# A change to a kernel

A Trainium2 kernel in Tile for eight cores. Each change is traced through the code before it is run; then its result is given, and at the end why.

## The inputs

From the reference program:

~~~python
D_MODEL = 1024
BATCH = 1
SEQ = 1024
DEPTH = 1
N_BRANCH = 4
MIX = D_MODEL // 4
ML_HEADS = 4
ML_DH = MIX // ML_HEADS
ML_CHUNK = 64
GLA_HEADS = 4
GLA_DH = MIX // GLA_HEADS
GLA_RANK = 16
GLA_TAU = 16.0
GLA_CHUNK = 16
CONF_WIDTH = 31
SC_WIDTH = 3
FFN_WIDTH = 3
FFN_HIDDEN = ((8 * D_MODEL // 3 + 255) // 256) * 256
EPS = 1e-6
IN_SPLITS = (
    ("ml_q", MIX), ("ml_k", MIX), ("ml_v", MIX), ("ml_o", MIX),
    ("ml_i", ML_HEADS), ("ml_f", ML_HEADS),
    ("gla_q", MIX), ("gla_k", MIX), ("gla_v", MIX), ("gla_r", MIX), ("gla_a", GLA_RANK),
    ("conf", 2 * MIX),
    ("sc", 3 * MIX),
    ("gate", N_BRANCH * D_MODEL),
)
IN_WIDTH = sum(w for _, w in IN_SPLITS)
kernel_name = "hybrid_gated_mlstm_gla_conformer_shortconv_block"
_drawn_inputs = setup_float32
def setup_float32(seed: int = 0) -> dict:
    key = jax.random.key(0)
    keys = list(jax.random.split(key, 40))
    def nrm(shape, scale):
        return jax.random.normal(keys.pop(), shape, jnp.float32) * scale
    L = DEPTH
    D = D_MODEL
    return {
        "x": nrm((BATCH, SEQ, D), 1.0),
        "c": nrm((BATCH, D), 1.0),
        "ada_w": nrm((L, D, 6 * D), 0.5 * D ** -0.5),
        "ada_b": nrm((L, 6 * D), 0.02),
        "tm_pre_g": 1.0 + nrm((L, D), 0.05),
        "tm_post_g": 1.0 + nrm((L, D), 0.05),
        "cm_pre_g": 1.0 + nrm((L, D), 0.05),
        "cm_post_g": 1.0 + nrm((L, D), 0.05),
        "w_in": nrm((L, D, IN_WIDTH), D ** -0.5),
        "ml_i_bias": nrm((L, ML_HEADS), 0.1),
        "ml_f_bias": 3.0 + nrm((L, ML_HEADS), 0.5),
        "ml_norm_g": 1.0 + nrm((L, MIX), 0.05),
        "w_ml_out": nrm((L, MIX, D), MIX ** -0.5),
        "gla_w_a2": nrm((L, GLA_RANK, MIX), GLA_RANK ** -0.5),
        "gla_a_bias": nrm((L, MIX), 0.1),
        "gla_norm_g": 1.0 + nrm((L, MIX), 0.05),
        "w_gla_out": nrm((L, MIX, D), MIX ** -0.5),
        "conf_dw_w": nrm((L, CONF_WIDTH, MIX), CONF_WIDTH ** -0.5),
        "conf_dw_b": nrm((L, MIX), 0.02),
        "conf_ln_g": 1.0 + nrm((L, MIX), 0.05),
        "conf_ln_b": nrm((L, MIX), 0.02),
        "w_conf_out": nrm((L, MIX, D), MIX ** -0.5),
        "conf_out_b": nrm((L, D), 0.02),
        "sc_dw_w": nrm((L, SC_WIDTH, MIX), SC_WIDTH ** -0.5),
        "w_sc_out": nrm((L, MIX, D), MIX ** -0.5),
        "merge_gate_b": nrm((L, N_BRANCH * D), 0.02),
        "w_o": nrm((L, D, D), D ** -0.5),
        "ffn_w_up": nrm((L, D, 2 * FFN_HIDDEN), D ** -0.5),
        "ffn_dw_w": nrm((L, FFN_WIDTH, 2 * FFN_HIDDEN), FFN_WIDTH ** -0.5),
        "ffn_w_down": nrm((L, FFN_HIDDEN, D), FFN_HIDDEN ** -0.5),
    }
def setup_float32(seed=0):
    import zlib
    import numpy as np
    out = dict(_drawn_inputs(seed))
    spreads = {}
    factors = {'tm_post_g': 3.828,
     'cm_pre_g': 2.903,
     'cm_post_g': 3.894,
     'ml_i_bias': 64.0,
     'ml_norm_g': 8.0,
     'gla_a_bias': 8.0,
     'gla_norm_g': 8.0,
     'conf_dw_b': 8.0,
     'conf_ln_g': 8.0,
     'conf_ln_b': 40.845,
     'conf_out_b': 29.215,
     'merge_gate_b': 8.0}
    for name, (base, spread) in spreads.items():
        noise = np.random.default_rng([zlib.crc32(name.encode()), seed]).standard_normal(out[name].shape)
        drawn = base * np.exp(spread * noise) if base else spread * noise
        out[name] = __import__('jax').numpy.asarray(drawn.astype(out[name].dtype))
    for name, factor in factors.items():
        out[name] = (out[name] * factor).astype(out[name].dtype)
    return out
def setup_inputs():
    return {k: jnp.asarray(v).astype(jnp.bfloat16) for k, v in setup_float32(0).items()}
~~~

## The kernel

This version passes the check below. Parts that the changes do not touch are left out, as marked.

~~~python
import numpy as np
import ml_dtypes
import concourse.bass as bass
import concourse.tile as tile
from concourse import mybir
from concourse import replica_groups as rgm
from concourse.libnrt import PhysicalAddress
BF = mybir.dt.bfloat16
F = mybir.dt.float32
I16 = mybir.dt.int16
A = mybir.ActivationFunctionType
O = mybir.AluOpType
X = mybir.AxisListType.X
ds = bass.ds
G8 = [list(range(8))]
EPS = 1e-6
NEG = -1e30
HW = 384
def input_shard_spec():
    return {
        "x": (None, ("core_a", "core_b", "hbm"), None),
        "c": (None, ("core_a", "core_b", "hbm")),
        "ada_w": (None, ("core_a", "core_b", "hbm"), None),
    }
# ... lines 25 to 45 left out
def kernel(tc, ins, outs):
    nc = tc.nc
    V, S, P, T = nc.vector, nc.scalar, nc.gpsimd, nc.tensor
# ... lines 49 to 54 left out
    with tc.sbuf_pool(name="sb", bufs=1) as sb, tc.psum_pool(name="ps", bufs=1) as ps:
        def psum(shape, dt, tag, bufs, name):
            return ps.tile(shape, dt, tag=tag, bufs=bufs, name=name)
        def mm(shape, name, dt=F):
            return psum(shape, dt, "mm", 4, name)
        def sm(shape, name, dt=F):
            return psum(shape, dt, "sm", 4, name)
        def t_(shape, dt, name, **k):
            return sb.tile(shape, dt, name=name, **k)
        live = []
        cap_now = [3.3]
        def ld(out, in_, cost=0.0, q=None, cap=None):
            cap = cap or cap_now[0]
            d = (q or nc.sync).dma_start(out=out, in_=in_)
            if cost:
                tot = 0.0
                for prev, c_ in reversed(live):
                    tot += c_
                    if tot >= cap:
                        tc.add_manual_dep(d.ins, prev.ins.name,
# ... lines 75 to 79 left out
        def v128(name):
            return ins[name][0, :].rearrange("(r c) -> r c", c=128)
# ... lines 82 to 115 left out
        def load_w1(j, cap=None):
            for k in (0, 4):
                ld(w1[j][:, k:k + 4], w_in[:, k:k + 4, ds(offs[j], 128)], 0.75, cap=cap)
        def load_wg(b):
            for k in (0, 4):
                ld(wg[b][:, k:k + 4], w_in[:, k:k + 4, ds(pid * 128 + 3352 + 1024 * b, 128)], 0.75)
        def row(r0, n, src, q=None):
            ld(R3[r0:r0 + n, :], src, q=q)
# ... lines 124 to 158 left out
        def a2a(dst, src, pat="R p S f -> S p R f"):
            with tc.collective(replica_groups=G8, shared_outs=[dst], sems=1) as cc:
                inc = cc.remote_dma_broadcast_einops(dst, src, remote_sem=cc.sems[0], rearrange=pat)
                cc.wait_inc(cc.sems[0], inc, acquire=[dst])
        def ag(dst, src):
            with tc.collective(replica_groups=G8, shared_outs=[dst], sems=1) as cc:
                inc = cc.remote_dma_broadcast_einops(dst, src, remote_sem=cc.sems[0], repeat="R p f -> S p R f")
                cc.wait_inc(cc.sems[0], inc, acquire=[dst])
        ET = mybir.EngineType
        with tc.manual_schedule(engines={ET.PE, ET.Activation, ET.DVE, ET.Pool}):
# ... lines 169 to 192 left out
            def mod_mm(w, n, name):
                pm = sm([128, 32], "pm" + name)
                for i in range(n):
                    T.matmul(pm[:, i:i + 1], w[:, 128 * i:128 * i + 128], cs[:], start=True, stop=True)
                mine = t_([128, n], F, "mm" + name)
                V.tensor_copy(mine[:], pm[:, 0:n])
                ev = t_([128, 8, n], F, "me" + name)
                res = t_([128, n], F, "mr" + name)
                def fin(bias):
                    V.tensor_reduce(out=res[:], in_=ev[:].rearrange("p r i -> p i r"), axis=X, op=O.add)
                    V.tensor_tensor(out=res[:], in0=res[:], in1=bias, op=O.add)
                return res, ev, mine, fin
            px = [mm([128, 4, 128], "px", BF) for _ in range(2)]
            def px_tr(i):
                for k in range(4):
                    T.transpose(px[i][:, k, :], xs[:, 512 * i + 128 * k:512 * i + 128 * k + 128], ident)
# ... lines 209 to 212 left out
            def to_cols(R, n, name):
                v = t_([128, n], F, name)
                pv = sm([128, n], "pv", BF)
                T.transpose(pv[:], R[0:n, :], ident[0:n, 0:n])
                V.tensor_copy(v[:], pv[:])
                return v
# ... lines 219 to 279 left out
            def diag(eng, i0):
                eng.tensor_tensor(out=dg[:, i0:i0 + 4, :], in0=ident.unsqueeze(1).to_broadcast([128, 4, 128]),
                                  in1=cw[:, i0:i0 + 4].unsqueeze(2).to_broadcast([128, 4, 128]), op=O.mult)
            for i0 in range(0, 28, 4):
                diag(P, i0)
            def modulate(k):
                o = hT[:, k // 2, :, k % 2, :]
                V.tensor_scalar(out=o, in0=o, scalar1=G1[:, k:k + 1], scalar2=SH1[:, k:k + 1], op0=O.mult, op1=O.add)
# ... lines 288 to 313 left out
            NS = (8, 8, 6)
            def load_dn(j, tags, after=None):
                n = 8 // len(tags)
                w = [t_([128, n, 1024], BF, f"w_dn{j}{i}", tag=tag) for i, tag in enumerate(tags)]
                for s4 in range(NS[j]):
                    r0 = 256 * s4 + 128 * j if j < 2 else 2048 + 128 * s4
                    d_ = ld(w[s4 // n][:, s4 % n], dn_d[r0:r0 + 128, :], 0.8)
                    if after is not None:
                        tc.add_manual_dep(d_.ins, after.ins.name,
                                          mybir.DependencyInfo(mybir.DependencyClass.Sync, mybir.DependencyReason.DATA), reason="behind the exchange")
                w_dn[j] = (lambda M, s4, cols: w[s4 // n][0:M, s4 % n, cols])
            def proj(w, h, name, k0=0, k1=8, p_=None):
                p_ = p_ or mm([128, 512], name)
                for kt in range(k0, k1):
                    T.matmul(toks(p_), w[:, kt, :], hT[:, kt // 2, 4 * h:4 * h + 4, kt % 2, :], start=kt == 0, stop=kt == 7)
                return p_
            def toks(p_):
                return p_[:].rearrange("p (s t) -> p s t", s=4)
# ... lines 332 to 334 left out
            def gate(b, h, k0=0, k1=8, p_=None):
                p_ = p_ or mm([128, 8, 64], "p2")
                for kt in range(k0, k1):
                    T.matmul(p_[:], wg[b][:, kt, :], hT[:, kt // 2, :, kt % 2, tsl[h]], start=kt == 0, stop=kt == 7)
                return p_
            def gate_fin(b, h, p2):
                S.activation(gs[b][:, h], p2[:], A.Tanh, scale=0.5, bias=hv[:, b:b + 1])
            def gblock(bh, extra=None):
                dst = [gr[b][:, h] for b, h in bh] + ([extra[0][:]] if extra else [])
                with tc.collective(replica_groups=G8, shared_outs=dst, sems=len(dst)) as cc:
                    incs = [cc.remote_dma_broadcast_einops(dst[i], gs[b][:, h], remote_sem=cc.sems[i], rearrange="R p S f -> S p R f") for i, (b, h) in enumerate(bh)]
                    if extra:
                        incs.append(cc.remote_dma_broadcast_einops(dst[-1], extra[1][:], remote_sem=cc.sems[len(bh)], repeat="R p f -> S p R f"))
                    for i in range(len(dst)):
                        cc.wait_inc(cc.sems[i], incs[i], acquire=[dst[i]])
            def a2a_many(pairs):
                with tc.collective(replica_groups=G8, shared_outs=[d[:] for d, _, _ in pairs], sems=len(pairs)) as cc:
                    incs = []
                    for i, (d, s_, kind) in enumerate(pairs):
                        kw = {"rearrange": "R p S f -> S p R f"} if kind else {"repeat": "R p f -> S p R f"}
                        incs.append(cc.remote_dma_broadcast_einops(d[:], s_[:], remote_sem=cc.sems[i], **kw))
                    for i, (d, _, _) in enumerate(pairs):
                        cc.wait_inc(cc.sems[i], incs[i], acquire=[d[:]])
# ... lines 358 to 369 left out
            def ab_step(k0, k1, js=(0, 1)):
                for kt in range(k0, k1):
                    if 0 in js and kt in (2, 3):
                        modulate(kt)
                    for i in [2 * j + h for j in js for h in range(2)]:
                        proj(w1[i // 2], i % 2, "p1", kt, kt + 1, pAB[i])
# ... lines 376 to 385 left out
            sxx = t_([128, 128], F, "sxx")
            S.activation(sxx[:], pxx[:], A.Copy)
            V.tensor_tensor(out=lf, in0=mn, in1=ll, op=O.subtract)
            V.tensor_tensor_scan(bl, ones4[:, 0:128], lf, 0.0, O.mult, O.add)
# ... lines 390 to 395 left out
            V.tensor_copy(sA[:, 0:4, :], toks(pAB[0]))
            S.activation(sA[:, 4:8, :], toks(pAB[1]), A.Copy)
            v1 = t_([128, 48], F, "v1")
            pv1 = sm([128, 32], "pv1", BF)
# ... lines 400 to 406 left out
            for i in range(2):
                T.matmul(pla[:, i, :], wa2[:, 128 * i:128 * i + 128], a_sb[:], start=True, stop=True)
            ab_step(4, 8, (1,))
            la = t_([128, 5, 2, 128], F, "la")
            for i in range(2):
                S.activation(la[:, 0, i, :], pla[:, i, :], A.Abs, bias=v1[:, 36 + i:37 + i])
            S.activation(la[:, 2], la[:, 0], A.Exp, scale=-1.0)
            S.activation(la[:, 3], la[:, 2], A.Ln, bias=1.0)
            for i in range(2):
                V.tensor_scalar(out=la[:, 1, i, :], in0=pla[:, i, :], scalar1=v1[:, 36 + i:37 + i], scalar2=0.0, op0=O.add, op1=O.min)
            V.tensor_tensor(out=ml_, in0=bl, in1=cm, op=O.add)
            V.tensor_copy(sB[:, 0:4, :], toks(pAB[2]))
            S.activation(sB[:, 4:8, :], toks(pAB[3]), A.Copy)
            a2a_many([(rA, sA, 1), (rB, sB, 1)])
            sc4 = t_([4, 16], F, "sc4")
# ... lines 422 to 428 left out
            pE = sm([128, 4, 128], "pE")
            T.matmul(pE[:], ident, negm.unsqueeze(1).to_broadcast([128, 4, 128]), start=True, stop=False)
            for h in range(4):
                T.matmul(pE[:, h, :], ndexp[:, 128 * h:128 * h + 128], cm, start=False, stop=h == 3)
            p20 = proj(w1[2], 0, "p1")
            pS = sm([128, 24], "pS")
            T.matmul(pS[:, 12:16], zz, d4, start=True, stop=True)
            T.matmul(pS[:, 0:12], ones4[:, 0:128], sc4[:, 0:12], start=True, stop=True)
            bg4 = bg[:].rearrange("p a (i s) -> p a i s", i=4)
            D3 = t_([128, 2, 320], F, "D3", tag="hx")
# ... lines 439 to 442 left out
            def decay(i):
                n = 32 * (i + 1)
                V.tensor_tensor(out=D3[:, :, o3[i]:o3[i] + n], in0=bg[:, :, n - 1:n].to_broadcast([128, 2, n]), in1=bg[:, :, 0:n], op=O.subtract)
            decay(3)
            S.activation(EkB[:, :, 192:320], D3[:, :, 192:320], A.Exp, scale=1.0 / 16)
            V.tensor_copy(zc[:], pS[:, 12:16])
            V.tensor_copy(pay[:, 129:137], pS[:, 0:8])
# ... lines 450 to 452 left out
            PW = t_([128, 4, 128], BF, "PW")
            for h in range(4):
                S.activation(PW[:, h, :], pE[:, h, :], A.Exp, bias=zc[:, h:h + 1])
            S.activation(sC[:, 0:4, 32:160], toks(p20), A.Copy)
            S.activation(sC[:, 1:5, 0:32], toks(p20)[:, :, 96:128], A.Copy)
            V.tensor_scalar(out=qzm[0:64, :, 0, :], in0=rA[0:64, 0:2, :], scalar1=0.125, scalar2=None, op0=O.mult)
            V.tensor_scalar(out=qzm[64:128, :, 1, :], in0=rA[64:128, 0:2, :], scalar1=0.125, scalar2=None, op0=O.mult)
# ... lines 460 to 484 left out
            for i in (2, 1, 0):
                decay(i)
            S.activation(EqA[:], D1[:].rearrange("p a i s -> p a (i s)"), A.Exp, scale=1.0 / 16)
            S.activation(EkA[:], D1[:].rearrange("p a i s -> p a (i s)"), A.Exp, scale=-1.0 / 16)
            payb = pay[:].bitcast(BF)
            pm_ = payb[:, 0:130].rearrange("p (a e) -> p a e", a=2)
            pg_ = payb[:, 130:258].rearrange("p (a e) -> p a e", a=2)
            S.activation(sC[:, 4:8, 32:160], toks(p21), A.Copy)
            S.activation(sC[:, 5:8, 0:32], toks(p21)[:, 0:3, 96:128], A.Copy)
            p30 = gate(3, 0, 0, 4)
            pSt = sm([128, 2, 130], "pSt")
            for a in range(2):
                T.matmul(pSt[:, a, :], ktm[:, 128 * a:128 * a + 128], vw[:, 2 * a:2 * a + 2, :], start=True, stop=True)
            V.tensor_copy(pm_[0:64], pSt[0:64, :, 0:65])
            V.tensor_copy(pm_[64:128], pSt[64:128, :, 65:130])
# ... lines 500 to 510 left out
            for a in range(2):
                T.matmul(pSg[:, a, :], kdt[:, a, :], vtg[:, 128 * a:128 * a + 128], start=True, stop=True)
            V.tensor_copy(pg_[0:64], pSg[0:64, :, 0:64])
            S.activation(pg_[64:128], pSg[64:128, :, 64:128], A.Copy)
            st = t_([128, 8, 140], F, "st", tag="la")
            a2a_many([(rC, sC, 1), (st, pay, 0)])
            stb = st[:].rearrange("p j c -> p (j c)").bitcast(BF).rearrange("p (j c) -> p j c", j=8)
            S.activation(EkB[:, :, 0:192], D3[:, :, 0:192], A.Exp, scale=1.0 / 16)
            S.activation(EqB[:], D2[:].rearrange("p a i s -> p a (i s)"), A.Exp, scale=1.0 / 16)
            S.activation(EqI[:], bg[:], A.Exp, scale=1.0 / 16)
            keep(S.preload_act_table_set("exp_and_others"))
            for i0 in range(28, 56, 4):
# ... lines 523 to 542 left out
            for a in range(2):
                T.matmul(pQ[:, a], rA[:, 2 + a, :], qzm[:, a], start=True, stop=True)
            pS2 = sm([128, 8], "pS2")
            T.matmul(pS2[:, 0:4], bl, d4, start=True, stop=True)
            T.matmul(pS2[:, 4:8], ml_, d4, start=True, stop=True)
            colv = t_([128, 8], F, "colv")
            S.activation(colv[:], pS2[:], A.Copy)
            ATm = t_([128, 4, 128], BF, "ATm")
            V.tensor_tensor(out=ATm[:], in0=pQ[:].rearrange("p a b t -> p (a b) t"), in1=PW[:], op=O.mult)
# ... lines 552 to 563 left out
            cth = t_([128, 2, 160], BF, "cth")
            S.activation(cth[:], rC[:, 2:4, :], A.Tanh, scale=0.5)
            pN = sm([128, 4, 65], "pN")
            for h in range(4):
                T.matmul(pN[:, h, :], ATm[:, h, :], vaug[:, h, :], start=True, stop=True)
            pG = sm([128, 2, 2, 128], "pG")
            for a in range(2):
                T.matmul(pG[:, a], kA[:, a, :], qA[:, a], start=True, stop=True)
            for a in range(2):
                for i in range(1, 4):
                    n = 32 * i
                    T.matmul(pG[0:n, a, :, n:n + 32], kB[:, a, o3[i - 1]:o3[i - 1] + n], qB[:, a, :, n - 32:n],
                             start=True, stop=True, skip_group_check=True)
            nI = t_([128, 4, 65], F, "nI")
            S.activation(nI[:], pN[:], A.Copy)
            sw = t_([128, 2, 130], BF, "sw")
            V.tensor_tensor(out=sw[:], in0=rC[:, 4:6, 30:160], in1=rC[:, 6:8, 30:160], op=O.mult)
# ... lines 581 to 586 left out
            scbg = t_([128, 2, 128], BF, "scbg")
            S.activation(scbg[:], pbg[:], A.Copy)
            og = t_([128, 4, 128], BF, "og")
            S.activation(og[:, 0:2], rA[:, 6:8, :], A.Tanh, scale=0.5)
            S.activation(og[:, 2:4], rB[:, 6:8, :], A.Tanh, scale=0.5)
            Xs = t_([128, 10, 8], F, "Xs")
            sv = st[:, :, 129:139].rearrange("p j c -> p c j")
            V.tensor_copy(Xs[:], sv)
            GM = t_([128, 10, 8], F, "GM")
# ... lines 596 to 604 left out
            L = t_([128, 6, 8], F, "Lw")
# ... lines 606 to 619 left out
            for i in range(4):
                S.activation(og[:, i, :], og[:, i, :], A.Identity, scale=hv[:, 4 + i:5 + i], bias=hv[:, 4 + i:5 + i])
            V.tensor_tensor(out=cs3[:, 3], in0=cs3[:, 1], in1=mlc, op=O.max)
            W2 = t_([128, 2, 8], F, "W2")
            V.tensor_copy(W2[0:64], W6[0:64, 0:4].rearrange("p (a b) j -> p a b j", b=2)[:, :, 0, :])
            V.tensor_copy(W2[64:128], W6[64:128, 0:4].rearrange("p (a b) j -> p a b j", b=2)[:, :, 1, :])
            prod = t_([128, 8, 258], BF, "prod")
            def prods(eng, c0, n, w_, j0, j1):
                nj = j1 - j0
                eng.tensor_tensor(out=prod[:, j0:j1, c0:c0 + 2 * n].rearrange("p j (a e) -> p j a e", a=2),
                                  in0=stb[:, j0:j1, c0:c0 + 2 * n].rearrange("p j (a e) -> p j a e", a=2),
                                  in1=w_[:, :, j0:j1].rearrange("p a j -> p j a").unsqueeze(3).to_broadcast([128, nj, 2, n]), op=O.mult)
            prods(P, 130, 64, W6[:, 4:6], 4, 8)
            prods(V, 130, 64, W6[:, 4:6], 0, 4)
# ... lines 634 to 645 left out
            def conv(i):
                for k in range(31):
                    T.matmul(pc[:, i, :], dg[:, 6 + 2 * k + i, :], cu[:, i, 2 + k:130 + k], start=k == 0, stop=k == 30)
# ... lines 649 to 662 left out
            GX = t_([128, 8, 128], BF, "GX")
            GS = t_([128, 8, 128], BF, "GS")
# ... lines 665 to 671 left out
            Cst = t_([128, 258], BF, "Cst")
            S.activation(Cst[:], pC[:], A.Copy)
            for i in range(2):
                S.activation(cd[:, i, :], pc[:, i, :], A.Identity, bias=v1[:, 38 + i:39 + i])
# ... lines 676 to 678 left out
            for h in range(4):
                a, b = h // 2, h % 2
                T.matmul(pX[:, h, :], qzm[:, a, b, :], Cst[:, 65 * a:65 * a + 65], start=True, stop=True)
            pO = sm([128, 4, 64], "pO")
            for h in range(4):
                a, b = h // 2, h % 2
                T.matmul(pO[:, h, :], ATg[:, h, :], vtg[:, 64 * h:64 * h + 64], start=True, stop=False)
                T.matmul(pO[:, h, :], qI[:, a, b, :], Cst[:, 130 + 64 * a:194 + 64 * a], start=False, stop=True)
            pct = sm([128, 2, 128], "pct", BF)
            for i in range(2):
                T.transpose(pct[:, i, :], cd[:, i, :], ident)
            H = t_([128, 8, 64], F, "H")
# ... lines 691 to 701 left out
            uc = t_([128, 2, 128], BF, "uc")
            def hpow(sl):
                V.tensor_reduce(out=hss[:, 0, sl], in_=hq[:, sl], axis=X, op=O.add)
                V.tensor_scalar(out=hs2[:, sl], in0=hss[:, 0, sl], scalar1=1.0 / 64, scalar2=EPS, op0=O.mult, op1=O.add)
                P.tensor_tensor(out=hss[:, 1, sl], in0=hs2[:, sl], in1=epsh[:, sl], op=O.pow)
            def hnorm(sl):
                V.tensor_tensor(out=Hn[:, sl], in0=H[:, sl], in1=hss[:, 1, sl].unsqueeze(2).to_broadcast([128, 4, 64]), op=O.mult)
            S.activation(hq[:, 4:8], pO[:], A.Square)
            S.activation(H[:, 4:8], pO[:], A.Copy)
            S.activation(GS[:], Gq[:].unsqueeze(2).to_broadcast([128, 8, 128]), A.Copy)
            V.tensor_tensor(out=hx[:, 1], in0=pX[:], in1=ex3[:, 1].unsqueeze(2).to_broadcast([128, 4, 65]), op=O.mult)
            V.tensor_tensor(out=hx[:, 0], in0=hx[:, 0], in1=hx[:, 1], op=O.add)
            V.bn_stats(bst[:], pct[:].rearrange("p a c -> p (a c)"))
            dn = hx[:, 0, :, 64:65].rearrange("p h o -> p (h o)")
            V.scalar_tensor_tensor(out=den[:, 0], in0=dn, scalar=-1.0, in1=dn, op0=O.mult, op1=O.max)
            V.bn_aggr(bag[:, 0:2], bst[:])
            V.tensor_tensor(out=den[:, 0], in0=den[:, 0], in1=ex3[:, 2], op=O.max)
            V.tensor_scalar(out=bag[:, 2:3], in0=bag[:, 1:2], scalar1=EPS, scalar2=None, op0=O.add)
            P.tensor_tensor(out=bag[:, 3:4], in0=bag[:, 2:3], in1=epsh[:, 0:1], op=O.pow)
            V.reciprocal(den[:, 1], den[:, 0])
            hpow(slice(4, 8))
            V.tensor_tensor(out=H[:, 0:4], in0=hx[:, 0, :, 0:64], in1=den[:, 1].unsqueeze(2).to_broadcast([128, 4, 64]), op=O.mult)
            S.activation(hq[:, 0:4], H[:, 0:4], A.Square)
            V.tensor_scalar(out=cn[:], in0=pct[:].rearrange("p a c -> p (a c)"), scalar1=bag[:, 0:1], scalar2=bag[:, 3:4],
                            op0=O.subtract, op1=O.mult)
            hpow(slice(0, 4))
            gate(1, 0, 3, 8, p10)
            gate_fin(1, 0, p10)
            p00 = gate(0, 0)
            pcn = sm([128, 2, 128], "pcn", BF)
            for i in range(2):
                T.transpose(pcn[:, i, :], cn[:, 128 * i:128 * i + 128], ident)
            for i in range(2):
                S.activation(cv[:, i, :], pcn[:, i, :], A.Identity, scale=hv[:, 8 + i:9 + i], bias=hv[:, 10 + i:11 + i])
            S.activation(ct2[:], cv[:], A.Tanh)
            gate_fin(0, 0, p00)
            def branch_t(b, w, u, t):
                py = mm([128, 8, 64], "py")
                for kt in range(8):
                    for i in range(2):
                        T.matmul(py[:, kt, :], w[:, i, 128 * kt:128 * kt + 128], u[:, i, t], start=i == 0, stop=(i == 1 and b != 2))
                    if b == 2:
                        T.matmul(py[:, kt, :], cob[:, 128 * kt:128 * kt + 128], ones[:, 0:64], start=False, stop=True)
                return py
            def gated_t(b, py, h):
                return V.scalar_tensor_tensor(out=mg[b][:, :, tsl[h]], in0=gr[b][:, h], scalar=0.0 if b < 2 and h else 1.0, in1=py[:], op0=O.add, op1=O.mult)
            y3 = branch_t(3, w_sc, us, tsl[0])
            p21 = gate(2, 1, 0, 4)
            V.tensor_tensor(out=og[:, 2:4], in0=og[:, 2:4], in1=rB[:, 6:8, :], op=O.mult)
            hnorm(slice(4, 8))
            hnorm(slice(0, 4))
            V.scalar_tensor_tensor(out=uc[:], in0=ct2[:], scalar=1.0, in1=cv[:], op0=O.add, op1=O.mult)
            def add_t(a, b, h):
                V.tensor_tensor(out=mg[a][:, :, tsl[h]], in0=mg[a][:, :, tsl[h]], in1=mg[b][:, :, tsl[h]], op=O.add)
            pu = sm([128, 4, 128], "pu", BF)
            for c in (1, 0):
                for i in (2 * c, 2 * c + 1):
                    T.transpose(pu[:, i, :], Hn[:, 2 * i:2 * i + 2, :].rearrange("p a b -> p (a b)"), ident)
            for c in (1, 0):
                V.tensor_tensor(out=uT[:, 2 * c:2 * c + 2], in0=pu[:, 2 * c:2 * c + 2], in1=og[:, 2 * c:2 * c + 2], op=O.mult)
            gated_t(3, y3, 0)
            bc = [128, 8, 64]
            GB = [t_([128, 8, 64], BF, f"GB{i}", tag=("D1", "PW", "ATm")[i]) for i in range(3)]
            for i, g_ in enumerate((Gp[:], G2[:], SH2)):
                S.activation(GB[i][:], g_.unsqueeze(2).to_broadcast(bc), A.Copy)
            mgd = mg[0]
            w_ = ((w_ml, uT[:, 0:2]), (w_gla, uT[:, 2:4]), (w_conf, uc))
            def branch(b, h):
                return branch_t(b, w_[b][0], w_[b][1], tsl[h])
            def merge(ys, h):
                gated_t(2, ys[0], h)
                last = gated_t(1, ys[1], h)
                add_t(2, 3, h)
                gated_t(0, ys[2], h)
                add_t(1, 2, h)
                add_t(0, 1, h)
                return last
            yA = [branch(2, 0), branch(1, 0)]
            gate(2, 1, 4, 8, p21)
            gate_fin(2, 1, p21)
            gblock([(2, 0), (1, 0), (0, 0), (2, 1)])
            yA.append(branch(0, 0))
            merge(yA, 0)
            p11 = gate(1, 1, 0, 4)
            keep(S.preload_act_table_set("natural_log_exp_and_others"))
            def warm_on(rhs, n):
                pw = sm([128, 512], "warm")
                for i in range(n):
                    T.matmul(pw[:], ident, rhs, start=True, stop=True)
            x1h = t_([128, 8, 128], BF, "x1h", tag="prod")
            h2a_ = t_([128, 2, 2, 8, 4, 64], BF, "h2a", tag="bigD")
            h2a = [h2a_[:, i] for i in range(2)]
            h2 = [[t_([128, 4, 64], BF, f"h2{h}{c}", tag=("EqA", "EkA")[c]) for c in range(2)] for h in range(2)]
            ysq = t_([128, 2, 8, 64], BF, "ysq", tag="hq")
            wx = t_([128, 2, 8, 64], BF, "wx", tag="sA")
            wy = t_([128, 2, 8, 64], BF, "wy", tag="sB")
            wr = t_([128, 2, 8, 64], BF, "wr", tag="x_own")
            x1g = t_([128, 2, 8, 64], BF, "x1g", tag="sC")
            rst = t_([128, 4, 2, 64], F, "rst")
            qd = t_([128, 2, 64], F, "qd")
            def w_o_part(p3, h, d0):
                for i in range(p3.shape[1]):
                    for kt in range(8):
                        T.matmul(p3[:, i, :], w_o[:, kt, 128 * (d0 + i):128 * (d0 + i) + 128], mgd[:, kt, tsl[h]], start=kt == 0, stop=kt == 7)
            def rstd(src, i, scale, bias):
                S.activation(rst[:, i, 0, :], src, A.Ln, scale=scale, bias=cbias[:, 0:1])
                if bias is None:
                    S.activation(rst[:, i, 1, :], rst[:, i, 0, :], A.Exp, scale=-0.5)
                else:
                    S.activation(rst[:, i, 1, :], rst[:, i, 0, :], A.Exp, scale=-0.5, bias=bias)
                return rst[:, i, 1, :]
            def rows_(r_, n=8):
                return r_.unsqueeze(1).to_broadcast([128, n, 64])
            def post_sq(h, p3):
                sls, n = [], 0
                for p_ in p3:
                    sls.append((p_, slice(n, n + p_.shape[1])))
                    n += p_.shape[1]
                for p_, sl in sls:
                    S.activation(ysq[:, h, sl], p_[:], A.Square)
                    V.tensor_tensor(out=wx[:, h, sl], in0=p_[:], in1=GX[:, sl, tsl[h]], op=O.mult)
                for p_, sl in sls:
                    V.tensor_tensor(out=wy[:, h, sl], in0=p_[:], in1=GB[0][:, sl], op=O.mult)
            def post(h):
                py_ = (sm if h else mm)([128, 64], "py_")
                pq = sm([128, 2, 64], "pq")
                pw_, pc_ = pq[:, 0, :], pq[:, 1, :]
                for p_, st_, sq in ((py_[:], ones, ysq), (pw_, None, ysq), (pc_, ones, wx)):
                    for k in range(8):
                        T.matmul(p_, GS[:, k, :] if st_ is None else st_, sq[:, h, k, :], start=k == 0, stop=k == 7)
                r1 = rstd(py_[:], h, 0.25 / 1024, cbias[:, 1:2])
                yield
                P.tensor_tensor(out=wr[:, h], in0=wy[:, h], in1=rows_(r1), op=O.mult)
                def ge1(b, p_):
                    S.activation(ge[:], p_[:], A.Exp, scale=-1.0, bias=hv[:, 12 + b:13 + b])
                    S.activation(ge[:], ge[:], A.Ln, bias=1.0)
                def ge2(b):
                    S.activation(gs[b][:, 1], ge[:], A.Exp, scale=-1.0, bias=cbias[:, 2:3])
                if h == 0:
                    ge1(1, p11)
                q = qd[:, h]
                V.tensor_tensor(out=q, in0=pw_, in1=r1, op=O.mult)
                V.scalar_tensor_tensor(out=q, in0=pc_, scalar=2.0, in1=q, op0=O.mult, op1=O.add)
                V.tensor_tensor(out=q, in0=q, in1=r1, op=O.mult)
                V.tensor_tensor(out=q, in0=q, in1=sxx[:, tsl[h]], op=O.add)
                V.tensor_scalar(out=q, in0=q, scalar1=0.0, scalar2=None, op0=O.max)
                r2 = rstd(q, 2 + h, 1.0 / 1024, None)
                if h == 0:
                    ge2(1)
                    ge1(0, p01)
                    ge2(0)
                V.tensor_tensor(out=x1h[:, :, tsl[h]], in0=wr[:, h], in1=xTo[:, :, tsl[h]], op=O.add)
                V.tensor_tensor(out=x1g[:, h], in0=x1h[:, :, tsl[h]], in1=GB[1][:], op=O.mult)
                for c in range(2):
                    ks = slice(4 * c, 4 * c + 4)
                    V.tensor_tensor(out=h2[h][c][:], in0=x1g[:, h, ks], in1=rows_(r2, 4), op=O.mult)
                    V.tensor_tensor(out=h2[h][c][:], in0=h2[h][c][:], in1=GB[2][:, ks], op=O.add)
                dst = [h2a[h][:, c].rearrange("p s k t -> p s (k t)") for c in range(2)]
                src = [h2[h][c][:].rearrange("p k t -> p (k t)") for c in range(2)]
                if h == 0:
                    dst += [gr[1][:, 1], gr[0][:, 1]]
                with tc.collective(replica_groups=G8, shared_outs=dst, sems=len(dst)) as cc:
                    incs = [cc.remote_dma_broadcast_einops(dst[c], src[c], remote_sem=cc.sems[c], repeat="R p f -> S p R f") for c in range(2)]
                    if h == 0:
                        for i in range(2):
                            incs.append(cc.remote_dma_broadcast_einops(dst[2 + i], gs[1 - i][:, 1], remote_sem=cc.sems[2 + i], rearrange="R p S f -> S p R f"))
                    for c in range(len(dst)):
                        cc.wait_inc(cc.sems[c], incs[c], acquire=[dst[c]])
            x1t = [t_([66, 1024], BF, f"x1t{h}", tag=("hx", "x1t1")[h]) for h in range(2)]
            def x1_tr(h):
                n = 62 if h == 0 else 66
                px1_ = sm([128, 8, 128], "px1", BF)
                for o_, t in ((0, slice(2, 64)),) if h == 0 else ((0, slice(64, 128)), (64, slice(0, 2))):
                    for d in range(8):
                        T.transpose(px1_[o_:o_ + t.stop - t.start, d, :], x1h[:, d, t], ident)
                S.activation(x1t[h][0:n, :], px1_[0:n].rearrange("p a b -> p (a b)"), A.Copy)
            p3a = [sm([128, n, 64], "p3") for n in (4, 3, 1)]
            for p_, d0 in zip(p3a, (0, 4, 7)):
# ... lines 880 to 882 left out
            post0 = post(0)
            next(post0)
            gate(1, 1, 6, 8, p11)
            p01 = gate(0, 1)
            ge = t_([128, 8, 64], F, "ge", tag="H")
            y3 = branch_t(3, w_sc, us, tsl[1])
            yB = [branch(b, 1) for b in (2, 1, 0)]
            for _ in post0:
                pass
            x1_tr(0)
            gated_t(3, y3, 1)
            behind = merge(yB, 1)
            load_dn(1, ["bigB0"], behind)
            load_dn(0, ["bigA0", "bigA1"], behind)
            v2 = to_cols(R2, 18, "v2")
            warm_on(x1g[:, 0], 2)
            def mid_b():
                p3b = [sm([128, 6, 64], "p3b"), sm([128, 2, 64], "p3b")]
                w_o_part(p3b[0], 1, 0)
                w_o_part(p3b[1], 1, 6)
                load_dn(2, ["w_o_s"])
                post_sq(1, p3b)
            U = [[t_([128, 1160], BF, f"U{j}{g}", tag=(f"w1_{j}", f"wg{j}")[g]) for g in range(2)] for j in range(3)]
            for j in range(3):
                for g in range(2):
                    V.memset(U[j][g][:, 0:66], 0.0)
                    V.memset(U[j][g][:, 1090:1092], 0.0)
            sa_tags = (("sA", "sB", "sC"), ("gr2", "gr3", "wg3"))
            ra_tags = (("rA", "rB", "rC"), ("x_own", "hTo", "mg0"))
            NT = (62, 66)
            def up_mm(h, j, between=None):
                M = 128
                pus = [mm([128, 8, 64], "pup") for g in range(2)]
                for i, (c, g) in enumerate(((0, 0), (0, 1), (1, 0), (1, 1)) if j == 0 else ((0, 0), (1, 0), (0, 1), (1, 1))):
                    for kt in range(4 * c, 4 * c + 4):
                        T.matmul(pus[g][0:M], w_up[:, kt, g, 128 * j:128 * j + M], h2a[h][:, c, :, kt % 4, :], start=kt == 0, stop=kt == 7)
                    if between and i == 1:
                        between()
                return pus
            def up_conv(h, j, pus):
                M = 128
                accs = []
                for g in range(2):
                    pu_ = pus[g]
                    u = U[j][g]
                    S.activation(u[0:M, 66:1090].rearrange("p (s t) -> p s t", s=8)[:, :, tsl[h]], pu_[0:M], A.Copy)
                    if h == 0:
                        base = u[0:M, 66:1090].rearrange("p (s t) -> p s t", s=8)
                        w_ = [base[:, :, 2 - k:64 - k] for k in range(3)]
                        nw, n = 8, 62
                    else:
                        w_ = [u[0:M, 2 - k:1154 - k].rearrange("p (w i) -> p w i", w=9)[:, :, 0:66] for k in range(3)]
                        nw, n = 9, 66
                    acc = t_([128, nw, n], BF, f"acc{h}{j}{g}", tag=f"gs{2 * (j % 2) + g}")
                    wv = v2[0:M, 9 * g + 3 * j:9 * g + 3 * j + 3]
                    a_ = acc[0:M]
                    S.activation(a_, w_[0], A.Copy, scale=wv[:, 2:3])
                    accs.append(acc)
                    yield
                    V.scalar_tensor_tensor(out=a_, in0=w_[1], scalar=wv[:, 1:2], in1=a_, op0=O.mult, op1=O.add)
                    V.scalar_tensor_tensor(out=a_, in0=w_[2], scalar=wv[:, 0:1], in1=a_, op0=O.mult, op1=O.add)
                return accs
            def run(g_):
                while True:
                    try:
                        next(g_)
                    except StopIteration as e:
                        return e.value
            def up(h, j):
                return run(up_conv(h, j, up_mm(h, j)))
            def up_act(h, j, accs):
                M = 128
                sl_ = t_(accs[0].shape, BF, f"sl{h}{j}", tag=f"gr{j % 2}")
                sa = t_([128, 8, NT[h]], BF, f"sa{h}{j}", tag=sa_tags[h][j])
                ra = t_([128, 8, NT[h]], BF, f"ra{h}{j}", tag=ra_tags[h][j])
                S.activation(sl_[0:M], accs[0][0:M], A.Silu)
                if h == 0:
                    V.tensor_tensor(out=sa[0:M], in0=sl_[0:M], in1=accs[1][0:M], op=O.mult)
                else:
                    V.tensor_tensor(out=sa[0:M, :, 0:64], in0=sl_[0:M, 1:9, 0:64], in1=accs[1][0:M, 1:9, 0:64], op=O.mult)
                    V.tensor_tensor(out=sa[0:M, :, 64:66], in0=sl_[0:M, 0:8, 64:66], in1=accs[1][0:M, 0:8, 64:66], op=O.mult)
                a2a(ra[:], sa[:])
                return ra
            fsq = t_([128, 8, 66], BF, "fsq", tag="hq")
            ob = [t_([128, 8, NT[h]], BF, f"ob{h}", tag=("EkB", "kB")[h]) for h in range(2)]
            ot = [[t_([128, 512], BF, f"ot{h}{c}", tag=(("xTo", "D1"), ("la", "PW"))[h][c]) for c in range(2)] for h in range(2)]
            hl = [h_.rearrange("p c s k t -> p (c s k t)").rearrange("p (s f) -> p s f", s=8) for h_ in h2a]
            wl = w_up[:].rearrange("p k g c -> p (k g c)")[:, 0:4096].rearrange("p (s f) -> p s f", s=8)
            land = ((hl[0][0:62], hl[0][64:126]), (hl[1][0:66], wl[0:66]))
            out_r = out[0, :, :].rearrange("(s t) f -> t s f", t=128)
            def gather0(dsts, srcs):
                with tc.collective(replica_groups=G8, shared_outs=dsts, sems=2, alternate_barrier_sems=True) as cc:
                    for arm in tc.SwitchCoreId([ET.Pool]):
                        me = arm.logical % 8
                        to = rgm.logical_to_physical_core_id(arm.logical - me, arm.node_id_4, trn_type="TRN2")
                        mask = rgm.get_dma_mask_from_physical(arm.pa.phys, to)
                        pa = PhysicalAddress.from_phys(to, node_id=arm.node_id_4)
                        for i in range(2):
                            cc.remote_dma(dsts[i][:, me, :], srcs[i], remote_sem=cc.sems[i], pid=pa.pnc, routing_id=pa.rid, dma_engine_mask=mask)
                        if me == 0:
# ... lines 983 to 988 left out
            def down_mm(h, acts, p_, d0, n_d):
                for d in range(d0, d0 + n_d):
                    for j in range(3):
                        M = 128
                        for s in range(NS[j]):
                            T.matmul(p_[:, d - d0, 0:NT[h]], w_dn[j](M, s, slice(128 * d, 128 * d + 128)), acts[j][0:M, s if j < 2 else (0, 2, 3, 4, 6, 7)[s], :],
                                     start=(j == 0 and s == 0), stop=(j == 2 and s == 5))
            rcol = t_([128, 2, 2], F, "rcol")
            def down_sq(h, p_, d0, n_d):
                n, sl = NT[h], slice(d0, d0 + n_d)
                S.activation(fsq[:, sl, 0:n], p_[:, :, 0:n], A.Square)
                V.tensor_tensor(out=ob[h][:, sl], in0=p_[:, :, 0:n], in1=Gc[:, sl].unsqueeze(2).to_broadcast([128, n_d, n]), op=O.mult)
            dps = {}
            def down_tr(h, d0, n_d):
                n = NT[h]
                if h not in dps:
                    dps[h] = ([sm([128, 4, 128], "po", BF) for _ in range(2)], sm([128, 8], "pqf"))
                po, pq = dps[h]
                for k in range(d0, d0 + n_d):
                    T.matmul(pq[0:n, 0:1], fsq[:, k, 0:n], ones[:, 0:1], start=k == 0, stop=k == 7)
                for d in range(d0, d0 + n_d):
                    T.transpose(po[d // 4][0:n, d % 4, :], ob[h][:, d, :], ident)
            def down_fin(h):
                n = NT[h]
                po, pq = dps[h]
                S.activation(rcol[0:n, h, 0:1], pq[0:n, 0:1], A.Ln, scale=1.0 / 1024, bias=cbias[0:n, 0:1])
                S.activation(rcol[0:n, h, 1:2], rcol[0:n, h, 0:1], A.Exp, scale=-0.5)
                hs = [po[c][0:n].rearrange("p a b -> p (a b)") for c in range(2)]
                V.scalar_tensor_tensor(out=ot[h][0][0:n], in0=hs[0], scalar=rcol[0:n, h, 1:2], in1=x1t[h][0:n, 0:512], op0=O.mult, op1=O.add)
                S.activation(ot[h][1][0:n], hs[1], A.Copy, scale=rcol[0:n, h, 1:2])
                V.tensor_tensor(out=ot[h][1][0:n], in0=ot[h][1][0:n], in1=x1t[h][0:n, 512:1024], op=O.add)
                gather0(list(land[h]), [ot[h][c][0:n] for c in range(2)])
                for c in range(2):
                    cs_ = slice(512 * c, 512 * c + 512)
                    fo = land[h][c]
                    if h == 0:
                        nc.sync.dma_start(out=out_r[2:64, :, cs_], in_=fo[0:62])
                    else:
                        nc.sync.dma_start(out=out_r[64:128, :, cs_], in_=fo[0:64])
                        nc.sync.dma_start(out=out_r[0:2, :, cs_], in_=fo[64:66])
            conv00 = up_conv(0, 0, up_mm(0, 0))
            next(conv00)
            next(conv00)
            mid_b()
            post1 = post(1)
            pus01 = up_mm(0, 1, lambda: next(post1))
            for _ in post1:
                pass
            keep(S.preload_act_table_set("silu_and_others"))
            actA = [up_act(0, 0, run(conv00)), up_act(0, 1, run(up_conv(0, 1, pus01))), up_act(0, 2, up(0, 2))]
            actB = [up_act(1, 0, up(1, 0)), up_act(1, 1, up(1, 1))]
            x1_tr(1)
            actB.append(up_act(1, 2, up(1, 2)))
            keep(S.preload_act_table_set("natural_log_exp_and_others"))
            pda = [mm([128, 4, 64], "pda") for _ in range(2)]
            for c in range(2):
                down_mm(0, actA, pda[c], 4 * c, 4)
                down_sq(0, pda[c], 4 * c, 4)
            down_tr(0, 0, 4)
            pdb = [mm([128, n, 66], "pdb") for n in (4, 2, 1, 1)]
            down_mm(1, actB, pdb[0], 0, 1)
            down_tr(0, 4, 4)
            down_fin(0)
            down_mm(1, actB, pdb[0][:, 1:4], 1, 3)
            down_sq(1, pdb[0], 0, 4)
            down_mm(1, actB, pdb[1], 4, 2)
            down_sq(1, pdb[1], 4, 2)
            down_tr(1, 0, 4)
            down_mm(1, actB, pdb[2], 6, 1)
            down_sq(1, pdb[2], 6, 1)
            down_tr(1, 4, 2)
            down_mm(1, actB, pdb[3], 7, 1)
            down_sq(1, pdb[3], 7, 1)
            down_tr(1, 6, 1)
            down_tr(1, 7, 1)
            down_fin(1)
~~~

## The check

Each version is built for the chip and then run in the instruction-level simulator with its race detector on. The run must end, and the outputs must be finite and agree with the reference within bounds. A version can fail by a data race, a semaphore race, a deadlock, NaN or inf, wrong values, a read of memory that it has not written, or a refusal by the build. The simulator fills memory that was never written with NaN and refuses most reads of bytes that still belong to an earlier tile. Tile gives a tile its slot at its first write; tiles of one tag take their slots in the order in which the code first writes them, while other ready work may be reordered; a deadlock over slots is found when the kernel is built.

## Change 1, to the kernel above

~~~diff
--- before.py
+++ after.py
@@ -735,8 +735,8 @@
                 S.activation(cv[:, i, :], pcn[:, i, :], A.Identity, scale=hv[:, 8 + i:9 + i], bias=hv[:, 10 + i:11 + i])
             S.activation(ct2[:], cv[:], A.Tanh)
             gate_fin(0, 0, p00)
-            def branch_t(b, w, u, t):
-                py = mm([128, 8, 64], "py")
+            def branch_t(b, w, u, t, pool=mm):
+                py = pool([128, 8, 64], "py")
                 for kt in range(8):
                     for i in range(2):
                         T.matmul(py[:, kt, :], w[:, i, 128 * kt:128 * kt + 128], u[:, i, t], start=i == 0, stop=(i == 1 and b != 2))
@@ -749,6 +749,7 @@
             p21 = gate(2, 1, 0, 4)
             V.tensor_tensor(out=og[:, 2:4], in0=og[:, 2:4], in1=rB[:, 6:8, :], op=O.mult)
             hnorm(slice(4, 8))
+            gated_t(3, y3, 0)
             hnorm(slice(0, 4))
             V.scalar_tensor_tensor(out=uc[:], in0=ct2[:], scalar=1.0, in1=cv[:], op0=O.add, op1=O.mult)
             def add_t(a, b, h):
@@ -759,15 +760,14 @@
                     T.transpose(pu[:, i, :], Hn[:, 2 * i:2 * i + 2, :].rearrange("p a b -> p (a b)"), ident)
             for c in (1, 0):
                 V.tensor_tensor(out=uT[:, 2 * c:2 * c + 2], in0=pu[:, 2 * c:2 * c + 2], in1=og[:, 2 * c:2 * c + 2], op=O.mult)
-            gated_t(3, y3, 0)
             bc = [128, 8, 64]
             GB = [t_([128, 8, 64], BF, f"GB{i}", tag=("D1", "PW", "ATm")[i]) for i in range(3)]
             for i, g_ in enumerate((Gp[:], G2[:], SH2)):
                 S.activation(GB[i][:], g_.unsqueeze(2).to_broadcast(bc), A.Copy)
             mgd = mg[0]
             w_ = ((w_ml, uT[:, 0:2]), (w_gla, uT[:, 2:4]), (w_conf, uc))
-            def branch(b, h):
-                return branch_t(b, w_[b][0], w_[b][1], tsl[h])
+            def branch(b, h, pool=mm):
+                return branch_t(b, w_[b][0], w_[b][1], tsl[h], pool)
             def merge(ys, h):
                 gated_t(2, ys[0], h)
                 last = gated_t(1, ys[1], h)
@@ -776,11 +776,10 @@
                 add_t(1, 2, h)
                 add_t(0, 1, h)
                 return last
-            yA = [branch(2, 0), branch(1, 0)]
+            yA = [branch(2, 0), branch(1, 0), branch(0, 0, sm)]
             gate(2, 1, 4, 8, p21)
             gate_fin(2, 1, p21)
             gblock([(2, 0), (1, 0), (0, 0), (2, 1)])
-            yA.append(branch(0, 0))
             merge(yA, 0)
             p11 = gate(1, 1, 0, 4)
             keep(S.preload_act_table_set("natural_log_exp_and_others"))
@@ -919,37 +918,30 @@
                     if between and i == 1:
                         between()
                 return pus
-            def up_conv(h, j, pus):
-                M = 128
-                accs = []
-                for g in range(2):
-                    pu_ = pus[g]
+            class Conv:
+                def __init__(self, h, j, pus):
+                    self.h, self.j, self.pus, self.accs, self.w = h, j, pus, [], []
+                def drain(self, g):
+                    h, j = self.h, self.j
                     u = U[j][g]
-                    S.activation(u[0:M, 66:1090].rearrange("p (s t) -> p s t", s=8)[:, :, tsl[h]], pu_[0:M], A.Copy)
+                    S.activation(u[:, 66:1090].rearrange("p (s t) -> p s t", s=8)[:, :, tsl[h]], self.pus[g][:], A.Copy)
                     if h == 0:
-                        base = u[0:M, 66:1090].rearrange("p (s t) -> p s t", s=8)
+                        base = u[:, 66:1090].rearrange("p (s t) -> p s t", s=8)
                         w_ = [base[:, :, 2 - k:64 - k] for k in range(3)]
                         nw, n = 8, 62
                     else:
-                        w_ = [u[0:M, 2 - k:1154 - k].rearrange("p (w i) -> p w i", w=9)[:, :, 0:66] for k in range(3)]
+                        w_ = [u[:, 2 - k:1154 - k].rearrange("p (w i) -> p w i", w=9)[:, :, 0:66] for k in range(3)]
                         nw, n = 9, 66
                     acc = t_([128, nw, n], BF, f"acc{h}{j}{g}", tag=f"gs{2 * (j % 2) + g}")
-                    wv = v2[0:M, 9 * g + 3 * j:9 * g + 3 * j + 3]
-                    a_ = acc[0:M]
-                    S.activation(a_, w_[0], A.Copy, scale=wv[:, 2:3])
-                    accs.append(acc)
-                    yield
-                    V.scalar_tensor_tensor(out=a_, in0=w_[1], scalar=wv[:, 1:2], in1=a_, op0=O.mult, op1=O.add)
-                    V.scalar_tensor_tensor(out=a_, in0=w_[2], scalar=wv[:, 0:1], in1=a_, op0=O.mult, op1=O.add)
-                return accs
-            def run(g_):
-                while True:
-                    try:
-                        next(g_)
-                    except StopIteration as e:
-                        return e.value
-            def up(h, j):
-                return run(up_conv(h, j, up_mm(h, j)))
+                    S.activation(acc[:], w_[0], A.Copy, scale=v2[:, 9 * g + 3 * j + 2:9 * g + 3 * j + 3])
+                    self.accs.append(acc)
+                    self.w.append(w_)
+                def taps(self, g):
+                    a_, i = self.accs[g][:], 9 * g + 3 * self.j
+                    for k in (1, 2):
+                        V.scalar_tensor_tensor(out=a_, in0=self.w[g][k], scalar=v2[:, i + 2 - k:i + 3 - k], in1=a_, op0=O.mult, op1=O.add)
+                def act(self):
+                    return up_act(self.h, self.j, self.accs)
             def up_act(h, j, accs):
                 M = 128
                 sl_ = t_(accs[0].shape, BF, f"sl{h}{j}", tag=f"gr{j % 2}")
@@ -1026,19 +1018,30 @@
                     else:
                         nc.sync.dma_start(out=out_r[64:128, :, cs_], in_=fo[0:64])
                         nc.sync.dma_start(out=out_r[0:2, :, cs_], in_=fo[64:66])
-            conv00 = up_conv(0, 0, up_mm(0, 0))
-            next(conv00)
-            next(conv00)
+            cv_ = Conv(0, 0, up_mm(0, 0))
+            cv_.drain(0)
+            cv_.taps(0)
+            cv_.drain(1)
             mid_b()
             post1 = post(1)
             pus01 = up_mm(0, 1, lambda: next(post1))
             for _ in post1:
                 pass
             keep(S.preload_act_table_set("silu_and_others"))
-            actA = [up_act(0, 0, run(conv00)), up_act(0, 1, run(up_conv(0, 1, pus01))), up_act(0, 2, up(0, 2))]
-            actB = [up_act(1, 0, up(1, 0)), up_act(1, 1, up(1, 1))]
-            x1_tr(1)
-            actB.append(up_act(1, 2, up(1, 2)))
+            cv_.taps(1)
+            acts = [[], []]
+            for h, j in ((0, 1), (0, 2), (1, 0), (1, 1), (1, 2)):
+                nx = Conv(h, j, up_mm(h, j) if (h, j) != (0, 1) else pus01)
+                nx.drain(0)
+                acts[cv_.h].append(cv_.act())
+                nx.drain(1)
+                nx.taps(0)
+                nx.taps(1)
+                cv_ = nx
+                if (h, j) == (1, 1):
+                    x1_tr(1)
+            acts[1].append(cv_.act())
+            actA, actB = acts
             keep(S.preload_act_table_set("natural_log_exp_and_others"))
             pda = [mm([128, 4, 64], "pda") for _ in range(2)]
             for c in range(2):
~~~

### Trace

1. The diff, hunk by hunk.
 - `branch_t` gains `pool=mm`, so its `[128, 8, 64]` fp32 tile (one 2 KiB bank) may come from tag "mm" or "sm", 4 buffers each.
 - `gated_t(3, y3, 0)` moves up between the two `hnorm` calls. It touches `gr[3]`, `y3`, `mg[3]`.
 - `branch` passes the pool on.
 - `branch(0, 0, sm)` joins `yA` before `gate(2, 1, 4, 8, p21)`; the later append goes.
 - `up_conv`, `run` and `up` become class `Conv` with `drain`, `taps`, `act`. Tags: `gs{2*(j%2)+g}`, `U[j][g]`, columns of `v2`.
 - The driver becomes a loop over (0,1), (0,2), (1,0), (1,1), (1,2), in which `nx.drain(0)` precedes `cv_.act()`.

2. Can the moved `gated_t(3, y3, 0)` stall DVE? It needs `y3`, whose matmuls are issued on PE before `p21`, and whose inputs `w_sc` and `us` are not produced by anything between the two places. It needs `gr[3][:, 0]`; the only exchange between the printed places and the old position is none, since `gblock([(2, 0), ...])` comes later in both versions. The bytes it reads therefore have the same producers. The allocation of `mg[3]` is in left-out lines, so a tag shared with some tile cannot be examined. `add_t(2, 3, 0)` in `merge` still comes after it. No fault is shown here.

3. Does the "sm" bank for `branch(0, 0, sm)` become free? The recent "sm" tiles in order are `pO`, `pct`, `pcn`, `pu`, then this `py`. With four buffers it needs one of these four released, and `pO` is the oldest. Readers of `pO` are `S.activation(hq[:, 4:8], pO[:], A.Square)` and `S.activation(H[:, 4:8], pO[:], A.Copy)`, both earlier on ACT and dependent on no later PE work. The next tiles, `p3a` times three, take the banks of `pct`, `pcn`, `pu`, and `pq` takes this `py`, read by `gated_t(0, ys[2], h)` inside `merge(yA, 0)`, which precedes `w_o_part`. That chain closes.

4. The "mm" chain now has one tile fewer: `p10`, `p00`, `y3`, `p21`, `yA[0]` (on `p10`), `yA[1]` (on `p00`), `p11` (on `y3`), `py_` (on `p21`), `p01` (on `yA[0]`), the second `y3` (on `yA[1]`), `yB` on `p11`, `py_`, `p01`. Each predecessor is read by `gate_fin`, `merge` or `post0` before its successor is written in code order; `ge1(0, p01)` lies in the drained `post0`, while the third `yB` is issued before that loop on PE, but PE may wait there because `ge1` needs only the earlier `p01` matmuls. No cycle appears. The inputs of `branch(0, 0)` are `uT[:, 0:2]`, written by the DVE loop `for c in (1, 0)` above it.

5. Are the tap weights the same? Old: `wv[:, 2:3]`, `wv[:, 1:2]`, `wv[:, 0:1]` with base `9g + 3j`. New: `drain` uses `9 * g + 3 * j + 2`; `taps` uses `i + 2 - k`, giving base+1 for k=1 and base+0 for k=2. For g=1, j=2 they are 17, 16, 15 of 18 columns. Windows are indexed by the same k. Values agree. `up_act` is looked up only when `act` is called, after its definition.

6. First conv: `drain(0)`, `taps(0)`, `drain(1)` equals two `next` calls of the old generator, and `cv_.taps(1)` equals its tail. Accumulators of (0,0) sit in tags gs0 and gs1.

7. The loop by hand, looking at tag slots. The pool is `tc.sbuf_pool(name="sb", bufs=1)`, and `t_([128, nw, n], BF, f"acc{h}{j}{g}", tag=...)` passes no `bufs`, so each gs tag holds one live tile.
 - Trip (0,1): `drain(0)` writes `acc010` in gs2, whose former holder is the gate tile. Then `act` of (0,0) runs Silu on `acc000`, and DVE multiplies by `acc001`. `drain(1)` writes `acc011` in gs3. No clash.
 - Trip (0,2): j%2 is 0, so `acc020` goes to gs0, held by `acc000`. Its last reader, the Silu of (0,0), was issued in the previous trip. `act` of (0,1) follows, then `acc021` goes to gs1, last read by the (0,0) product. No clash.
 - Trip (1,0): j%2 is again 0, so `acc100` also goes to gs0, now held by `acc020`. The readers of `acc020` include `S.activation(sl_[0:M], accs[0][0:M], A.Silu)` of (0,2). At this point `cv_` is still (0,2), and its `act()` comes after `nx.drain(0)`.

8. Can that first write of `acc100` ever proceed? It is `S.activation(acc[:], w_[0], A.Copy, ...)` on ACT. It needs gs0 released by `acc020`, which happens only after the Silu of (0,2). That Silu is also on ACT, one call later in code order. The region is `tc.manual_schedule(engines={ET.PE, ET.Activation, ET.DVE, ET.Pool})`, which names Activation, so ACT's order is the one written; the Trainium skill's PSUM page also states that the ScalarE queue is strict FIFO. The write waits for the Silu, and the Silu stands behind the write: a closed cycle.

9. Could something else break the cycle? In the removed driver `up_act(0, 2, up(0, 2))` finished issuing the Silu before `up(1, 0)` allocated `acc100`, so the order there was sound. A second buffer would, but none is given. The alternation j%2 separates consecutive convs only where j changes parity; (0,2) to (1,0) goes from 2 to 0.

10. Remaining trips, briefly: (1,1) uses gs2/gs3, last read by `act` of (0,1); (1,2) uses gs0/gs1, last read by `act` of (1,0), issued in trip (1,1). `x1_tr(1)` after (1,1) uses an "sm" tile and `x1h`, already complete. The PSUM pairs of `up_mm` are drained in each trip. Only the (1,0) trip is broken.

11. Weighing: the branch move and the renamed weights show no fault. The slot cycle on gs0 at the change of half is certain on every schedule that keeps ACT's written order, and it is met while slots are assigned, before any value or race could appear. The forecast is a deadlock over the gs0 slot found when the kernel is built.

Verdict before the run: it deadlocks (chance of passing: 4 in 100).

### Result

The version deadlocked.

~~~text
concourse.bass_interp.DeadlockException: Deadlock detected!
Tile acc100_1661 (needed by I-1662, InstActivation from kernel.py::936) is waiting for a slot of tag 'gs0' of pool 'sb' (bufs=1); all of that tag's slots are held by acc020_1624.
Tile pup_1736 (needed by I-1745, InstMatmult from kernel.py::917) is waiting for a slot of tag 'mm' of pool 'ps' (bufs=4); all of that tag's slots are held by pup_1643, pup_1679, pup_1680, pup_1735.
If the tiles on a line above must be live at the same time, raise bufs= for their tag or give some of them another tag.
Core 0, ins I-1666, InstActivation from kernel.py::950 deadlocked waiting for instruction I-1662, InstActivation from kernel.py::936 to start in instruction I-1666
Core 0, ins I-1667, InstTensorTensor from kernel.py::952 deadlocked waiting for instruction I-1666, InstActivation from kernel.py::950 to complete in instruction I-1667
Core 0, ins I-1670, InstRemoteDMABroadcastHostgenTriggerAnt from kernel.py::161 deadlocked waiting for instruction I-1667, InstTensorTensor from kernel.py::952 to complete in instruction I-1670
Core 0, ins I-1671, InstRemoteWaitInc from kernel.py::162 deadlocked waiting for instruction I-1670, InstRemoteDMABroadcastHostgenTriggerAnt from kernel.py::161 to complete in instruction I-1671
Core 0, ins I-1672, InstActivation from kernel.py::927 deadlocked waiting for instruction I-1666, InstActivation from kernel.py::950 to start in instruction I-1672
Core 0, ins I-1674, InstActivation from kernel.py::936 deadlocked waiting for instruction I-1672, InstActivation from kernel.py::927 to complete in instruction I-1674
Core 0, ins I-1675, InstTensorScalarPtr from kernel.py::942 deadlocked waiting for instruction I-1662, InstActivation from kernel.py::936 to complete in instruction I-1675
Core 0, ins I-1675, InstTensorScalarPtr from kernel.py::942 deadlocked waiting for instruction I-1667, InstTensorTensor from kernel.py::952 to start in instruction I-1675
[cut]
~~~

## Trying a fix

Steps 7 and 8 found this fault: `acc100_1661` needs `gs0`, held by `acc020_1624`, and I-1666, the Silu of (0,2) at line 950, stands behind I-1662. The `pup_1736` line follows, since ACT stops draining. Consecutive convs need different tags, so parity must count `h` too.

~~~diff
--- before.py
+++ after.py
@@ -933,5 +933,5 @@
                         w_ = [u[:, 2 - k:1154 - k].rearrange("p (w i) -> p w i", w=9)[:, :, 0:66] for k in range(3)]
                         nw, n = 9, 66
-                    acc = t_([128, nw, n], BF, f"acc{h}{j}{g}", tag=f"gs{2 * (j % 2) + g}")
+                    acc = t_([128, nw, n], BF, f"acc{h}{j}{g}", tag=f"gs{2 * ((h + j) % 2) + g}")
                     S.activation(acc[:], w_[0], A.Copy, scale=v2[:, 9 * g + 3 * j + 2:9 * g + 3 * j + 3])
                     self.accs.append(acc)
~~~

The six convs now take parities 0, 1, 0, 1, 0, 1. Each accumulator follows one two convs older, whose `act()` came a trip earlier. All four gs tags already held second-half tiles, so no tag grows. The `sl` tiles still repeat `gr0`, but each is read by the product issued before the next Silu. The risk left is a second fault in the moved `sm` tile or the reordered exchanges; none is seen, so a pass is likely. Chance of passing: 88 in 100.

The patched version passed the check.

The pass confirms that counting `h` in the parity clears the slot cycle; the patched version was not run on a chip. The patch cures the fault and gives up nothing: `nx.drain(0)` still precedes `cv_.act()`. The forecast's "Each accumulator follows one two convs older" is false for (0,0) and (0,1), whose accumulators are the first accumulators in their tags. The pass rests on the whole version, so no hunk is proven alone. No other printed place needs mending.

## Why change 1 failed

The rule that decides the case is that a tag with one buffer cannot take a new tile while the last read of its holder stands later on the engine that makes the new tile's first write. It comes from `bufs=1` in the code and from the written order that `manual_schedule` keeps for Activation. Before the change the same `gs` formula was safe, because the old driver finished each `up_act` before the next conv's first write.

On a chip. The build stops while the instructions are being ordered, so no program exists and nothing reaches a chip.

The trace in hindsight. Steps 7 and 8 decided it.

Step 4 has false words: "Each predecessor is read by `gate_fin`, `merge` or `post0` before its successor is written in code order". The readers of `p11` and `p01` stand in the part of `post0` drained after the `yB` branches that take their slots. Its "`ge1` needs only the earlier `p01` matmuls" is also false: `ge1(0, p01)` rewrites `ge`, which `ge2(1)` reads first. Neither makes a cycle, since those inputs come from earlier PE work. The quoted words also miss the reader of the first `y3`: it is the moved `gated_t(3, y3, 0)`, which stands before `p11` is written.

Step 7's "former holder is the gate tile" for gs2 rests on left-out allocations, as do `mg[3]` in step 2 and `p10` in step 4. The patched version's pass shows that no build deadlock comes from the branch move.

To carry over. When a driver is reordered so that the next stage's first write precedes the previous stage's last read on the same engine, list the single-slot tag of every consecutive pair, including where an inner index wraps (j from 2 to 0), and check that the two differ.
